# A change to a kernel

A Trainium2 kernel in Tile. Each change is traced through the code before it is run; then its result is given, and at the end why.

## The inputs

From the reference program:

~~~python
D_MODEL = 1024
BATCH = 1
SEQ = 512
DEPTH = 2
GRID_W = 64
CTX_LEN = 256
HEAD_DIM = 64
ATTN_DIM = D_MODEL // 2
N_Q_HEADS = ATTN_DIM // HEAD_DIM
N_KV_HEADS = N_Q_HEADS // 4
Q_PER_KV = N_Q_HEADS // N_KV_HEADS
KV_DIM = N_KV_HEADS * HEAD_DIM
GMLP_DIM = D_MODEL - ATTN_DIM
GMLP_GROUP_DIM = 128
N_GMLP_GROUPS = GMLP_DIM // GMLP_GROUP_DIM
CHUNK = 128
MIX_DIM = ATTN_DIM + GMLP_DIM
IN_DIM = ATTN_DIM + 2 * KV_DIM + 2 * GMLP_DIM
FF_DIM = 4 * D_MODEL
Q_BLOCK = 128
ROPE_THETA = 10000.0
EPS = 1e-6
N_MOD = 6
kernel_name = "hybrid_gmlp_gqa_prefix_dit"
_drawn_inputs = setup_inputs
def setup_inputs(seed: int = 0) -> dict:
    key = jax.random.key(seed)
    ks = jax.random.split(key, 17)
    f32 = jnp.float32
    nrm = lambda k, shape, s: (jax.random.normal(k, shape, f32) * s)
    gain = lambda k, shape: 1.0 + 0.02 * jax.random.normal(k, shape, f32)
    return {
        "x": nrm(ks[0], (BATCH, SEQ, D_MODEL), 1.0),
        "c": nrm(ks[1], (BATCH, D_MODEL), 1.0),
        "ctx": nrm(ks[2], (BATCH, CTX_LEN, D_MODEL), 1.0),
        "c_ctx": nrm(ks[3], (D_MODEL,), 1.0),
        "w_mod": nrm(ks[4], (DEPTH, D_MODEL, N_MOD * D_MODEL), D_MODEL ** -0.5),
        "b_mod": nrm(ks[5], (DEPTH, N_MOD * D_MODEL), 0.02),
        "norm1_g": gain(ks[6], (DEPTH, D_MODEL)),
        "w_in": nrm(ks[7], (DEPTH, D_MODEL, IN_DIM), D_MODEL ** -0.5),
        "q_norm_g": gain(ks[8], (DEPTH, HEAD_DIM)),
        "k_norm_g": gain(ks[9], (DEPTH, HEAD_DIM)),
        "gmlp_norm_g": gain(ks[10], (DEPTH, GMLP_DIM)),
        "w_spatial": nrm(ks[11], (DEPTH, N_GMLP_GROUPS, CHUNK, CHUNK), CHUNK ** -0.5),
        "b_spatial": gain(ks[12], (DEPTH, N_GMLP_GROUPS, CHUNK)),
        "w_out": nrm(ks[13], (DEPTH, MIX_DIM, D_MODEL), MIX_DIM ** -0.5),
        "norm2_g": gain(ks[14], (DEPTH, D_MODEL)),
        "w_ff1": nrm(ks[15], (DEPTH, D_MODEL, FF_DIM), D_MODEL ** -0.5),
        "w_ff2": nrm(ks[16], (DEPTH, FF_DIM, D_MODEL), FF_DIM ** -0.5),
    }
def setup_inputs(seed=0):
    import zlib
    import numpy as np
    out = dict(_drawn_inputs(seed))
    spreads = {}
    factors = {'ctx': 3.367,
     'norm1_g': 4.145,
     'q_norm_g': 8.0,
     'k_norm_g': 8.0,
     'gmlp_norm_g': 7.095,
     'b_spatial': 7.271,
     'norm2_g': 2.863}
    for name, (base, spread) in spreads.items():
        noise = np.random.default_rng([zlib.crc32(name.encode()), seed]).standard_normal(out[name].shape)
        drawn = base * np.exp(spread * noise) if base else spread * noise
        out[name] = __import__('jax').numpy.asarray(drawn.astype(out[name].dtype))
    for name, factor in factors.items():
        out[name] = (out[name] * factor).astype(out[name].dtype)
    return out
~~~

## The kernel

This version passes the check below. Parts that the changes do not touch are left out, as marked.

~~~python
from contextlib import ExitStack, nullcontext
import numpy as np
import concourse.bass as bass
import concourse.tile as tile
from concourse import mybir
from concourse._compat import with_exitstack
F32 = mybir.dt.float32
F32R = mybir.dt.float32r
I32 = mybir.dt.int32
AF = mybir.ActivationFunctionType
ALU = mybir.AluOpType
AX = mybir.AxisListType
D = 1024
KT = 8
SEQ = 512
CTX = 256
T = SEQ + CTX
DEPTH = 2
HD = 64
EPS = 1e-6
GELU_A = 0.044715
GELU_S = GELU_A * float(np.sqrt(2.0 / np.pi))
PK1 = {"c": (0, 8), "cc": (8, 16), "bmod": (16, 112), "ng": (112, 144), "gn": (144, 152), "ident": (152, 280), "sel": (280, 312)}
PK2 = {"qg": (0, 64), "kg": (64, 128), "bs": (128, 640)}
LATE = (3, None)
PAR = {"KF": 1, "XO": 1, "MS": 3, "KB": 6, "S0": 200.0, "S2": 1.0, "BK": 1, "CS": 0, "S1": 2400.0, "NS": 2, "CX": 0,
       "FM0": 'DA', "FM1": '', "FC": 7, "MP": [0, 1], "YC": [0, 1], "YK": [0], "RM": {}, "WP": ['out1', 'out0'],
       "QP": [1], "R1": [1], "R2": [1], "SK": [0], "VG": [], "VL": [0], "LP": {}, "SQ": 0, "CL": 0, "MQ": 0,
       "FG0": [[0, 1], [2, 3]], "FG1": [[0, 1], [2], [3]], "QK0": 10000.0, "QK1": 9300.0, "TURN0": 3600.0,
       "TURN1": 5800.0, "G0": 13600.0, "G1": 22100.0, "T0": 6600.0, "T1": 7000.0, "TC": 1000.0, "PV0": 3100.0,
       "PV1": 9800.0, "NC": 21600.0, "REL": 4100.0, "MV": 260.0, "NP": 14, "P0": 1600.0, "P1": 3400.0, "PC": 1300.0,
       "N001": 3500.0, "N010": 1800.0, "N011": 2000.0, "N101": 2600.0, "N110": 2000.0, "N111": 3900.0}
def once(fn):
    left = [fn]
    return lambda: left.pop()() if left else None
class Flow:
    def __init__(self):
        self.vt = 0.0
        self.todo = []
        self.n = 0
        self.fillers = []
        self.busy = False
    def defer(self, delay, fn):
        self.n += 1
        self.todo.append((self.vt + delay, self.n, fn))
        self.todo.sort(key=lambda e: e[:2])
    def tick(self, ns=0.0):
        self.vt += ns
        if self.busy:
            return
        self.busy = True
        while self.todo and self.todo[0][0] <= self.vt:
            self.todo.pop(0)[2]()
        self.busy = False
    def fill(self, until):
        while self.vt < until:
            if not self.fillers:
                nxt = min([until] + [e[0] for e in self.todo])
                self.vt = max(self.vt, nxt)
            else:
                try:
                    if next(self.fillers[0]) == "wait":
                        nxt = min([until] + [e[0] for e in self.todo])
                        self.vt = max(self.vt, nxt)
                except StopIteration:
                    self.fillers.pop(0)
            self.tick()
    def fill0(self, until):
        while self.vt < until:
            self.vt = max(self.vt, min([until] + [e[0] for e in self.todo]))
            self.tick()
    def step(self):
        while self.fillers:
            try:
                if next(self.fillers[0]) != "wait":
                    break
                return
            except StopIteration:
                self.fillers.pop(0)
        self.tick()
    def drain(self):
        while self.todo:
            self.fill(self.todo[0][0] + 1e-6)
    def run_fillers(self):
        while self.fillers:
            self.fill(self.vt + 1.0)
FILL0 = "mmoooooooomomom.mom.mom.mom.mo.oo"
EARLY = [f"A{i}" for i in range(7, 3, -1)] + [f"B{i}" for i in range(7)] + ["C0", "C1"] + [f"A{i}" for i in range(7, 3, -1)]
PLAN = (("w0", "w1", "x0", "kv", "A0", "u2", "A1", "A2", "x1", "B0", "B1", "B2"),
        ("u0", "u3", "A0", "A1", "kv", "u1", "u2", "B0", "B1"))
def block_order():
    o = []
    mod = lambda j: [("mod", 0, j, kb) for kb in range(0, 4, 1 if j < 4 else 2)]
    tok = lambda l, g: [("tok", l, g, kb) for kb in range(2)]
    for l in range(DEPTH):
        if l == 0:
            o += mod(0) + mod(2) + tok(0, 0)[:1] + mod(1) + mod(3) + [("ctx",)] * (not PAR["XO"]) + tok(0, 0)[1:] + [("ctx",)] * PAR["XO"]
        else:
            o += tok(l, 0)
        for s in PLAN[l]:
            if s[0] in "uw":
                o.append(("u", l, int(s[1])))
            elif s in ("A0", "B0"):
                o += tok(l, 3 if s == "A0" else 4)
        o += tok(l, 1) + tok(l, 2)
        if LATE[l] is not None:
            o.append(("u", l, LATE[l]))
        if l == 0:
            o += mod(4) + mod(5)
            rest = mod(6) + mod(7) + mod(8) + mod(9) + mod(10) + mod(11)
            n = 0
            for c in FILL0:
                if c == "m":
                    o.append(rest.pop(0))
                elif c == "o":
                    if n % 4 == 0:
                        o.append(("out", 0, 0, n // 4))
                    n += 1
            o += rest
        else:
            o += [("out", l, 0, nb) for nb in range(4)]
        o += [("out", l, 1, nb) for nb in range(4)]
        o += [("ff1", l, m) for m in range(4)]
        for ch in range(8):
            if ch < 7:
                o.append(("ff1", l, ch * 4 + 4))
            o += [("ff2", l, ch, nb) for nb in range(4)]
            if ch < 7:
                o += [("ff1", l, ch * 4 + 4 + i) for i in range(1, 4)]
    return o
@with_exitstack
def trunk(ctx: ExitStack, tc: tile.TileContext, xT, pk1, pk2, rope, wsT, w_mod, w_tok, w_u, w_out, w_ff1, w_ff2, outT):
    nc = tc.nc
    vec, act, pe, pool_e = nc.vector, nc.scalar, nc.tensor, nc.gpsimd
    fl = Flow()
    const = ctx.enter_context(tc.tile_pool(name="const", bufs=1))
    units = ctx.enter_context(tc.tile_pool(name="units", bufs=1))
    ring = ctx.enter_context(tc.tile_pool(name="ring", bufs=1))
    tmp = ctx.enter_context(tc.tile_pool(name="tmp", bufs=1))
    psum = ctx.enter_context(tc.tile_pool(name="psum", bufs=1, space=bass.MemoryType.PSUM))
    seq = [0]
    def nm(s):
        seq[0] += 1
        return f"{s}_{seq[0]}"
    def unit(tag, shape, dt=F32R):
        return units.tile(shape, dt, tag=tag, name=nm(tag))
    def tw(shape, dt=F32):
        return tmp.tile(shape, dt, tag="w", name=nm("w"), bufs=3)
    def tsm(shape, dt=F32):
        return tmp.tile(shape, dt, tag="s", name=nm("s"), bufs=3)
    def tk(shape, dt=F32R):
        return tmp.tile(shape, dt, tag="k", name=nm("k"), bufs=1)
    def small(n, dt=F32, tag="m", bufs=9):
        return tmp.tile([128, n], dt, tag=tag, name=nm(tag), bufs=bufs)
    def pa():
        return psum.tile([128, 1024], F32, tag="a", name=nm("pa"), bufs=2)
    def pb(shape=(128, 512)):
        return psum.tile(list(shape), F32, tag="b", name=nm("pb"), bufs=2)
    def pt(shape=(128, 512)):
        return psum.tile(list(shape), F32, tag="t", name=nm("pt"), bufs=2)
    def mm(out, a, b, start, stop, n):
        pe.matmul(out, a, b, start=start, stop=stop)
        fl.vt += max(n / 2.4, 113.0) + 3.0
    def split(hi, lo, src, eng=None):
        act.copy(hi, src)
        (eng or vec).tensor_tensor(out=lo, in0=src, in1=hi.bitcast(F32), op=ALU.subtract)
    order = block_order()
    dram = {"mod": w_mod, "tok": w_tok, "u": w_u, "out": w_out, "ff1": w_ff1, "ff2": w_ff2}
    state = {"pos": 0, "live": 0, "freed": 0}
    ready = []
    RING = 4
    held = []
    def convert():
        if held:
            split(*held.pop(0))
    def pump():
        while state["live"] < RING and state["pos"] < len(order):
            key = order[state["pos"]]
            if key == ("ctx",):
                for i in range(4):
                    nc.sync.dma_start(X[i][:, :, SEQ:T], xT[i][:, :, SEQ:T])
                state["pos"] += 1
                continue
            src = dram[key[0]]
            for i in key[1:]:
                src = src[i]
            early = EARLY[state["pos"]] if state["pos"] < len(EARLY) else None
            if early:
                raw = unit(early, [128, 1024], F32)
            elif key[0] == "mod":
                two = [ring.tile([128, 1024], F32, tag=t, name=nm(t), bufs=RING) for t in ("hi", "lo")]
                for i in range(2):
                    nc.sync.dma_start(two[i], w_mod[0, key[2], key[3] + i])
                ready.append((key, *two))
                state["pos"] += 1
                state["live"] += 1
                continue
            else:
                raw = ring.tile([128, 1024], F32, tag="raw", name=nm("raw"), bufs=2)
            nc.sync.dma_start(raw, src)
            if key[0] == "mod":
                ready.append((key, raw, None))
                state["pos"] += 1
                continue
            hi = ring.tile([128, 1024], F32R, tag="hi", name=nm("hi"), bufs=RING)
            lo = ring.tile([128, 1024], F32R, tag="lo", name=nm("lo"), bufs=RING)
            if held is None:
                split(hi, lo, raw, pool_e if "%s%d" % key[:2] in PAR["WP"] else vec)
            else:
                held.append((hi, lo, raw))
            ready.append((key, hi, lo))
            state["pos"] += 1
            state["live"] += 1
    def settle():
        state["live"] -= state["freed"]
        state["freed"] = 0
        pump()
    def take(*key):
        if not ready:
            settle()
        k, hi, lo = ready.pop(0)
        assert k == key, (k, key)
        return hi, lo
    def release(n=1):
        state["freed"] += n
        fl.defer(PAR["REL"], settle)
    def rsqrt(v, n, l=0):
        if l:
            y = small(n)
            pool_e.tensor_tensor(out=y, in0=v, in1=mhalf[:, 0:n], op=ALU.pow)
            return y
        yi = small(n, I32)
        vec.tensor_scalar(yi, v.bitcast(I32), -0.5, 1595932665.0, op0=ALU.mult, op1=ALU.add)
        y = yi.bitcast(F32)
        t, r = small(n), small(n)
        vec.tensor_tensor(out=t, in0=y, in1=y, op=ALU.mult)
        vec.scalar_tensor_tensor(out=t, in0=t, scalar=-0.703952253, in1=v, op0=ALU.mult, op1=ALU.mult)
        vec.scalar_tensor_tensor(out=y, in0=t, scalar=1.681914091, in1=y, op0=ALU.add, op1=ALU.mult)
        vec.tensor_tensor(out=t, in0=y, in1=y, op=ALU.mult)
        vec.tensor_tensor(out=r, in0=t, in1=v, op=ALU.mult)
        vec.tensor_scalar(t, r, 0.375, -1.25, op0=ALU.mult, op1=ALU.add)
        vec.tensor_tensor(out=t, in0=t, in1=r, op=ALU.mult)
        vec.scalar_tensor_tensor(out=y, in0=t, scalar=1.875, in1=y, op0=ALU.add, op1=ALU.mult)
        return y
    c1 = const.tile([128, 312], F32, name="c1")
    nc.sync.dma_start(c1, pk1)
    P1 = lambda k: c1[:, PK1[k][0]:PK1[k][1]]
    ident = P1("ident")
    ones = const.tile([128, 128], F32, name="ones")
    pool_e.memset(ones, 1.0)
    mhalf = const.tile([128, 8], F32, name="mhalf")
    pool_e.memset(mhalf, -0.5)
    X = [unit(f"X{i}", [128, 2, T], F32) for i in range(4)]
# ... lines 254 to 256 left out
    sc = const.tile([128, 8, 2], F32, name="silu")
    cin = c1[:, 0:16].rearrange("p (c k) -> p k c", c=2)
    act.activation(sc, cin, AF.Tanh, scale=0.5)
    vec.scalar_tensor_tensor(out=sc, in0=sc, scalar=1.0, in1=cin, op0=ALU.add, op1=ALU.mult)
    vec.tensor_scalar_mul(sc, sc, 0.5)
    S32 = const.tile([128, 8, 32], F32, name="S32")
    vec.tensor_copy(S32.rearrange("p k (r c) -> p k r c", c=2), sc.unsqueeze(2).broadcast_to([128, 8, 16, 2]))
    modT = [const.tile([128, 48, 2], F32, name=f"modT{l}") for l in range(DEPTH)]
    Amod = [[const.tile([128, 8, 2], F32, name=f"A{l}{w}") for w in range(2)] for l in range(DEPTH)]
    def mod_chunk(l, j, lag=1200.0):
        ps = pb()
        ns = PAR["NS"] if j < 4 else 4
        rows = ns * 32
        for kb in range(0, 4, ns // 2):
# ... lines 271 to 282 left out
        def fin():
            p4 = pt((128, 4, 2))
            for a in range(4):
                pe.matmul(p4[a * 32:a * 32 + 32], P1("sel")[0:rows], tr[0:rows].rearrange("p (m a i) -> p a m i", m=4, a=4)[:, a, :, 0:2], start=True, stop=True)
            mod_store(l, j, p4)
# ... lines 288 to 292 left out
    def mod_wide(l):
        raw = tk([128, 2, 512], F32)
        def load(i):
            j, k = divmod(i, KT)
            if j < 12:
                (nc.gpsimd if PAR["MQ"] else nc.sync).dma_start(raw[:, k % 2, :], w_mod[l, j, k // 2][:, (k % 2) * 512:(k % 2) * 512 + 512])
        load(0)
        for j in range(12):
# ... lines 301 to 332 left out
            if nc_ == 1:
                yield
    def mod_store(l, j, src, nc_=2):
        b0 = PK1["bmod"][0] + l * 48 + j * 4
        vec.tensor_tensor(out=modT[l][:, j * 4:j * 4 + 4, 0:nc_], in0=src, in1=c1[:, b0:b0 + 4].unsqueeze(2).broadcast_to([128, 4, nc_]), op=ALU.add)
        if j // 2 in (1, 4):
            w, k0 = (0 if j // 2 == 1 else 1), (j % 2) * 4
            g0 = PK1["ng"][0] + (l * 2 + w) * 8 + k0
            vec.scalar_tensor_tensor(out=Amod[l][w][:, k0:k0 + 4, 0:nc_], in0=modT[l][:, j * 4:j * 4 + 4, 0:nc_], scalar=1.0,
                                     in1=c1[:, g0:g0 + 4].unsqueeze(2).broadcast_to([128, 4, nc_]), op0=ALU.add, op1=ALU.mult)
    cx = kv0 = None
    ET = mybir.EngineType
    EN = {"D": ET.DVE, "P": ET.PE, "A": ET.Activation, "G": ET.Pool}
    def region(name):
        e = PAR["RM"].get(name, "")
        return tc.manual_schedule(engines={EN[c] for c in e}) if e else nullcontext()
    def run(gen):
        for _ in gen:
            fl.tick()
    class Norm:
        def __init__(self, l, w, off, n, cond):
            self.l, self.w, self.off, self.n, self.cond = l, w, off, n, cond
            self.acc = None
            self.tagn = 1 << (2 * l + w)
        def step(self, k):
            off, n = self.off, self.n
            if k == 0:
                tg = "acc0" if off == 0 else "acc1"
                self.acc = tmp.tile([128, n], F32, tag=tg, name=nm(tg), bufs=1)
                act.activation(self.acc, xk(0)[:, off:off + n], AF.Square)
                return
            sq = (tw if self is cx and PAR['SQ'] else tsm)([128, n])
            act.activation(sq, xk(k)[:, off:off + n], AF.Square)
            eng = pool_e if k < 7 and PAR["NP"] & self.tagn or self is cx else vec
            eng.tensor_tensor(out=self.acc, in0=self.acc, in1=sq, op=ALU.add)
# ... lines 368 to 382 left out
        def diag(self, r):
            nt = self.n // 128
            self.dg = tw([128, nt, 128])
            vec.tensor_copy(self.dg, r.unsqueeze(2).broadcast_to([128, nt, 128]))
        def bcast(self):
            self.bc = pt()
            for t in range(self.n // 128):
                pe.transpose(self.bc[:, t * 128:t * 128 + 128], self.dg[:, t, :], ident)
        def apply(self, h, ks=range(KT), between=None):
            l, w, off, n, cond = self.l, self.w, self.off, self.n, self.cond
            B = lambda k: modT[l][:, w * 24 + k, cond:cond + 1]
            def low(k, t):
                (pool_e if k % 2 < PAR['LP'].get('%d%d%d' % (l, w, off // 256), 0) else vec).scalar_tensor_tensor(out=h[k][:, 1, off:off + n], in0=t, scalar=B(k), in1=h[k][:, 0, off:off + n].bitcast(F32), op0=ALU.add, op1=ALU.subtract)
# ... lines 396 to 406 left out
        def finish_later(self, h, d1=None):
            def one():
                self.sums()
                fl.defer(d1 or PAR["N1%d%d" % (self.l, self.w)], two)
            def two():
                self.bcast()
                self.apply(h)
            fl.defer(PAR["N0%d%d" % (self.l, self.w)], one)
    class TokProj:
        def __init__(self, l, grp, h, npair, sink):
            self.h, self.npair, self.sink, self.left = h, npair, sink, npair
            self.key = ("tok", l, grp)
            self.wb = {}
            self.early = PAR["BK"] == 1 and kv0 is None
        def passes(self, k):
            if k // 4 not in self.wb:
                self.wb[k // 4] = take(*self.key, k // 4)
            hi, lo = self.wb[k // 4]
            c = slice((k % 4) * 256, (k % 4 + 1) * 256)
            hk = self.h[k]
            return lambda ts: ((hk[:, 0, ts], hi[:, c]), (hk[:, 0, ts], lo[:, c]), (hk[:, 1, ts], hi[:, c]))
        def bank(self, tp):
            ps = (pt if self.early else pb)((128, 2, 256))
            self.left -= 1
            for t in range(2):
                ts = slice((tp * 2 + t) * 128, (tp * 2 + t + 1) * 128)
                for k in range(KT):
                    for i, (a, b) in enumerate(self.passes(k)(ts)):
                        mm(ps[:, t, :], a, b, k == 0 and i == 0, k == KT - 1 and i == 2, 256)
                    if k % 4 == 3:
                        if self.left == 0 and t == 1:
                            release()
                        fl.tick()
            self.sink(tp, ps)
            fl.tick()
        def wide(self, ks=range(KT)):
            if 0 in ks:
                self.left -= 2
                self.ps = [pa().rearrange("p (t n) -> p t n", t=2) for _ in range(2)]
            for k in ks:
                for t in range(4):
                    ts = slice(t * 128, t * 128 + 128)
                    for i, (a, b) in enumerate(self.passes(k)(ts)):
                        mm(self.ps[t // 2][:, t % 2, 0:256], a, b, k == 0 and i == 0, k == KT - 1 and i == 2, 256)
                fl.tick()
            if KT - 1 in ks:
                for tp in range(2):
                    self.sink(tp, self.ps[tp][:, :, 0:256])
    DENSE = {0: ((0, 384), (384, 384)), 1: ((0, 512),)}
    def fm_mms(dst, pairs, off, n):
        tot, i = 3 * len(pairs), 0
        for whi, wlo, rhi, rlo in pairs:
            for a, b in ((whi, rhi), (whi, rlo), (wlo, rhi)):
                mm(dst, a, b[:, off:off + n], i == 0, i == tot - 1, n)
                i += 1
    def w8(wb, R):
        whi, wlo = wb
        return [(whi[:, k * 128:k * 128 + 128], wlo[:, k * 128:k * 128 + 128], R[k][:, 0, :], R[k][:, 1, :]) for k in range(KT)]
    def w4(wb, m, R):
        whi, wlo = wb
        o = (m % 2) * 128
        return [(whi[:, k * 256 + o:k * 256 + o + 128], wlo[:, k * 256 + o:k * 256 + o + 128], R[k][:, 0, :], R[k][:, 1, :]) for k in range(4)]
    def consts(l):
        k2 = const.tile([128, 640], F32, tag="k2", name=nm("k2"))
# ... lines 471 to 474 left out
        G = const.tile([128, 2, 2, 4, 64], F32, tag="G", name=nm("G"))
# ... lines 476 to 482 left out
        wr = ring.tile([128, 512], F32, tag="raw", name=nm("raw"), bufs=2)
        nc.sync.dma_start(wr, wsT[l])
        ws = const.tile([128, 2, 512], F32R, tag="ws", name=nm("ws"))
        split(ws[:, 0, :], ws[:, 1, :], wr)
        vec.tensor_scalar_mul(P2("bs"), P2("bs"), 0.5)
        gnh = const.tile([128, 4], F32, tag="gnh", name=nm("gnh"))
# ... lines 489 to 491 left out
    def layer(l, h, nxt, K, kv=None, kv0=0):
        last = l == DEPTH - 1
        TQ = SEQ if last else T
        NP = TQ // 256
        dense = DENSE[l]
        nd, dn = len(dense), dense[0][1]
        P2, G, ws, gnh = K
        kA = unit("B0", [128, 2, T])
        kB = unit("B1", [128, 2, T])
        V = unit("B2", [128, 6, 2, 128])
        Q = []
        def qk(ps4, tp, nh, which):
            sq = tsm([128, 2, nh, 64])
            act.activation(sq, ps4, AF.Square)
            ss = small(2 * nh)
            vec.tensor_reduce(out=ss.rearrange("p (a b) -> p a b", b=nh), in_=sq, axis=AX.X, op=ALU.add)
            t1 = tw([128, 2, nh, 64])
            if tp < 2:
                bcast = lambda a: a.unsqueeze(2).broadcast_to([128, 2, nh, a.shape[-1]])
                vec.tensor_tensor(out=t1, in0=ps4, in1=bcast(G[:, which, 0, tp * 2:tp * 2 + 2, :]), op=ALU.mult)
                t2 = tsm([128, 2, nh, 64])
                for hf in range(2):
                    o, i = slice(hf * 32, hf * 32 + 32), slice(32 - hf * 32, 64 - hf * 32)
                    vec.tensor_tensor(out=t2[:, :, :, o], in0=ps4[:, :, :, i], in1=bcast(G[:, which, 1, tp * 2:tp * 2 + 2, o]), op=ALU.mult)
                (pool_e if l in PAR['R1'] else vec).tensor_tensor(out=t1, in0=t1, in1=t2, op=ALU.add)
            else:
                g = P2(("qg", "kg")[which]).unsqueeze(1).unsqueeze(1).broadcast_to([128, 2, nh, 64])
                vec.tensor_tensor(out=t1, in0=ps4, in1=g, op=ALU.mult)
            vec.tensor_scalar(ss, ss, 1.0 / HD, EPS, op0=ALU.mult, op1=ALU.add)
            r = rsqrt(ss, 2 * nh, l)
            (pool_e if l in PAR['R2'] else vec).tensor_tensor(out=t1, in0=t1, in1=r.rearrange("p (a b) -> p a b", b=nh).unsqueeze(3).broadcast_to([128, 2, nh, 64]), op=ALU.mult)
            return t1
        def stack(t1, nh, which):
            stk = tk([128, 2, nh, 192 if which else 128])
            act.copy(stk[:, :, :, 0:64], t1)
            (pool_e if l in PAR['SK'] else vec).tensor_tensor(out=stk[:, :, :, 64:128], in0=t1, in1=stk[:, :, :, 0:64].bitcast(F32), op=ALU.subtract)
            if which:
                act.copy(stk[:, :, :, 128:192], t1)
            return stk
        def turn(stk, tp, plan):
            for dst, hs in plan:
                p = pt()
                for i, (hh, c0) in enumerate(hs):
                    for t in range(2):
                        o = i * 256 + t * 128
                        pe.transpose(p[:, o:o + 128], stk[:, t, hh, c0:c0 + 128].bitcast(F32), ident)
                act.copy(dst[:, :, tp * 256:tp * 256 + 256], p.rearrange("p (h t) -> p h t", h=2))
            fl.vt += 110.0 * 4 * len(plan)
        turns = []
        def turned(t1, nh, which, tp, plan):
            late = []
            @once
            def one():
                stk = stack(t1, nh, which)
                late.append(once(lambda: turn(stk, tp, plan)))
                fl.defer(PAR["TURN%d" % l], late[0])
            def all_of_it():
                one()
                late[0]()
            turns.append(all_of_it)
            fl.defer(PAR["QK%d" % l], one)
        def sink_kv(tp, ps):
            t1 = qk(ps[:, :, 0:128].rearrange("p t (h d) -> p t h d", d=64), tp, 2, 1)
            vps = ps[:, :, 128:256].rearrange("p t (h d) -> p t h d", d=64)
            vd = V[:, tp * 2:tp * 2 + 2]
            act.copy(vd[:, :, :, 0:64], vps)
            vec.tensor_tensor(out=vd[:, :, :, 64:128], in0=vps, in1=vd[:, :, :, 0:64].bitcast(F32), op=ALU.subtract)
            turned(t1, 2, 1, tp, [(kA, [(0, 0), (1, 0)]), (kB, [(0, 64), (1, 64)])])
        def sink_q(grp):
            def f(tp, ps):
                if tp == 0:
                    for f_ in mixes if grp else ():
                        f_()
                    if not grp:
                        for f_ in mixes[0:NP]:
                            f_()
                        for g in range(2):
                            split_gm(g, f"G{g}", pool_e)
                    Q.extend(unit(f"B{3 + grp * 2 + i}", [128, 2, T]) for i in range(2))
                t1 = qk(ps.rearrange("p t (h d) -> p t h d", d=64), tp, 4, 0)
                turned(t1, 4, 0, tp, [(Q[grp * 2 + i], [(2 * i, 0), (2 * i + 1, 0)]) for i in range(2)])
            return f
        if kv is None:
            kv = TokProj(l, 0, h, 3, None)
        kv.sink = sink_kv
        with region('kv%d' % l):
            kv.wide(range(kv0, KT))
        U = [unit(f"C{i}", [128, 2, T], F32) for i in range(2)]
        def gelu2(dst, src, shape):
            t = tsm(shape)
            act.activation(t, src, AF.Square)
            vec.scalar_tensor_tensor(out=t, in0=t, scalar=1.0 / GELU_A, in1=src, op0=ALU.add, op1=ALU.mult)
            act.activation(t, t, AF.Tanh, scale=GELU_S)
            if dst is None:
                dst = t
            vec.scalar_tensor_tensor(out=dst, in0=t, scalar=1.0, in1=src, op0=ALU.add, op1=ALU.mult)
            return dst
        upart = {}
        def u_part(m, part):
            off, n = ((0, SEQ), (SEQ, CTX))[part]
            if part == 0:
                upart[m] = take("u", l, m)
            ps = (pt if PAR["BK"] == 2 and m and not part else pb)()[:, 0:n]
            fm_mms(ps, w8(upart[m], h), off, n)
            if part:
                release()
            fl.tick()
            gelu2(U[m // 2][:, m % 2, off:off + n], ps, [128, n])
        def u_tile(m):
            wb = take("u", l, m)
            ps = pb() if nd == 1 and m < 2 else pa()
            for i, (off, n) in enumerate(dense):
                fm_mms(ps[:, i * 512:i * 512 + n], w8(wb, h), off, n)
                if i == nd - 1:
                    release()
                fl.tick()
                u, src = U[m // 2][:, m % 2, off:off + n], ps[:, i * 512:i * 512 + n]
                if m == LATE[l]:
                    v = gelu2(None, src, [128, n])
                    pool_e.tensor_tensor(out=u, in0=v, in1=u, op=ALU.mult)
                else:
                    gelu2(u, src, [128, n])
        mixes = []
        def sink_g(gp):
            def f(tp, ps):
                v = gelu2(None, ps.rearrange("p t n -> p (t n)"), [128, 512])
                st = small(24, tag="bn", bufs=2).rearrange("p (a b) -> p a b", b=6)
                mv = small(8, tag="mv", bufs=2).rearrange("p (a b) -> p a b", b=2)
                for i in range(4):
                    vec.bn_stats(out=st[:, i, :], in_=v[:, i * 128:i * 128 + 128])
                    vec.bn_aggr(out=mv[:, i, :], in_=st[:, i, :])
                ve = small(4)
                vec.tensor_scalar(ve, mv[:, :, 1], 4 * EPS, None, op0=ALU.add)
                r = rsqrt(ve, 4, l)
                for i in range(4):
                    (pool_e if l in PAR['VG'] else vec).tensor_scalar(v[:, i * 128:i * 128 + 128], v[:, i * 128:i * 128 + 128], mv[:, i, 0:1], r[:, i:i + 1], op0=ALU.subtract, op1=ALU.mult)
                if len(mixes) > 1:
                    mixes[-2]()
                vg = unit(("B5", "B6")[len(mixes) % 2], [128, 2, 512])
                split(vg[:, 0, :], vg[:, 1, :], v, pool_e if l in PAR['VL'] else vec)
                @once
                def mixing():
                    mx = pt((128, 2, 256))
                    for g in range(2):
                        for t in range(2):
                            c = slice(t * 256 + g * 128, t * 256 + g * 128 + 128)
                            w = slice((gp * 2 + g) * 128, (gp * 2 + g) * 128 + 128)
                            for i, (a, b) in enumerate(((0, 0), (0, 1), (1, 0))):
                                mm(mx[:, g, t * 128:t * 128 + 128], vg[:, a, c], ws[:, b, w], i == 0, i == 2, 128)
                    u = U[gp][:, :, tp * 256:tp * 256 + 256]
                    e = tsm([128, 2, 256])
                    for g in range(2):
                        G_ = gp * 2 + g
                        to = u if G_ == LATE[l] else e
                        vec.scalar_tensor_tensor(out=to[:, g, :].rearrange("p (t q) -> p t q", t=2), in0=mx[:, g, :].rearrange("p (t q) -> p t q", t=2),
                                                 scalar=gnh[:, G_:G_ + 1], in1=P2("bs")[:, G_ * 128:G_ * 128 + 128].unsqueeze(1).broadcast_to([128, 2, 128]),
                                                 op0=ALU.mult, op1=ALU.add)
                    gs = [g for g in range(2) if gp * 2 + g != LATE[l]]
                    gs = slice(gs[0], gs[-1] + 1)
                    pool_e.tensor_tensor(out=u[:, gs], in0=e[:, gs], in1=u[:, gs], op=ALU.mult)
                mixes.append(mixing)
                fl.defer(PAR["G%d" % l], mixing)
            return f
        GM = []
        def split_gm(g, home, eng):
            gm = unit(home, [128, 2, T])
            src = U[g // 2][:, g % 2, 0:TQ]
            act.copy(gm[:, 0, 0:TQ], src)
            eng.tensor_tensor(out=gm[:, 1, 0:TQ], in0=src, in1=gm[:, 0, 0:TQ].bitcast(F32), op=ALU.subtract)
            GM.append(gm)
        with region('proj%d' % l):
            gproj = {}
            for s in PLAN[l]:
                if s[0] == "u":
                    u_tile(int(s[1]))
                elif s[0] in "wx":
                    u_part(int(s[1]), "wx".index(s[0]))
                elif s == "kv":
                    kv.bank(2)
                else:
                    gp = "AB".index(s[0])
                    if s[1] == "0":
                        gproj[gp] = TokProj(l, 3 + gp, h, NP, sink_g(gp))
                    gproj[gp].bank(int(s[1]))
        with region('q%d' % l):
            for g in range(2):
                qp = TokProj(l, 1 + g, h, NP, sink_q(g))
                for tp in range(NP):
                    qp.bank(tp)
            if LATE[l] is not None:
                u_tile(LATE[l])
        def make_gm():
            for g in range(2, 4):
                split_gm(g, f"A{g}", pool_e if g > 2 or l == 0 else vec)
        def gate(i, m, off, n, src):
            for a, b, cond in ((0, SEQ, 0), (SEQ, T, 1)):
                s, e = max(a, off), min(b, off + n)
                if s < e:
                    xs = xk(m)[:, s:e]
                    vec.scalar_tensor_tensor(out=xs, in0=src[:, s - off:e - off], scalar=modT[l][:, i * 8 + m, cond:cond + 1], in1=xs, op0=ALU.mult, op1=ALU.add)
        def proj4(keys, R, i, passes, bank, post=None, gates=None):
            wbs = {}
            for pi, parts in enumerate(passes):
# ... lines 695 to 714 left out
        def attn_tile(j, blk, hh, qt, st):
# ... lines 716 to 751 left out
            def third():
                if hh == 0:
                    st["mix"] = tmp.tile([128, 256], F32, tag="mix", name=nm("mix"), bufs=1)
# ... lines 755 to 766 left out
                t = tmp.tile([64, 256], F32, tag="pv", name=nm("pv"), bufs=1)
                act.copy(t, o[64:128, 0:256])
                vec.tensor_tensor(out=mix[hh * 64:hh * 64 + 64, :], in0=o[0:64, 0:256], in1=t, op=ALU.add)
                if hh == 1:
                    vec.tensor_tensor(out=mix, in0=o[:, 256:512], in1=mix, op=ALU.mult)
                    b = slice(blk * 256, blk * 256 + 256)
                    split(Q[j][:, 0, b], Q[j][:, 1, b], mix, pool_e if l in PAR['QP'] else vec)
                    done[ctxq] += 1
            fl.defer(PAR["T%d" % l] if not ctxq else PAR["TC"], second)
        def attention(blks, period):
            goal = fl.vt
            for j in range(4):
                for f in turns[0:3 + NP * (1 + j // 2)]:
                    f()
                for blk in blks:
                    st = {}
                    for hh in range(2):
                        for qt in range(2):
                            attn_tile(j, blk, hh, qt, st)
                            fl.tick()
                            if last:
                                goal += period
                                fl.fill(goal)
                            else:
                                goal = max(goal, fl.vt) + period
                                fl.step()
                                fl.fill0(goal)
        def gm_out():
            make_gm()
            yield from proj4(("out", l, 0), GM, 2, [dense], "b")
        def mods(js):
            for j in js:
                yield from mod_chunk(0, j)
        def mixed(a, b):
            for c in FILL0:
                if c == ".":
                    yield "wait"
                else:
                    next(a if c == "o" else b)
                    yield
            yield from a
            yield from b
# ... lines 809 to 815 left out
        h2, held = [], []
        def finish2(nr):
            if not h2:
                h2.extend(unit(f"A{k}", [128, 2, T]) for k in range(8))
            nr.finish_later(h2)
        def outpost(m, off):
            nr = n2[off]
            nr.step(m)
            if m == 7:
                if done[0] == 8:
                    finish2(nr)
                else:
                    held.append(nr)
        fl.fillers = [gm_out(), proj4(("out", l, 1), Q, 2, [[p[0:2]] for p in order2], "b", outpost, gates)]
# ... lines 830 to 841 left out
        H = {}
        def relu2(m, src, off, n):
            hd = H[m]
            r = tw([128] + list(src.shape[1:]))
            act.activation(r, src, AF.Relu)
            hi = hd[:, 0, off:off + n]
            lo = hd[:, 1, off:off + n]
            if len(src.shape) == 3:
                hi, lo = (a.rearrange("p (a b) -> p a b", a=src.shape[1]) for a in (hi, lo))
            act.activation(hi, r, AF.Square)
            vec.tensor_tensor(out=r, in0=r, in1=r, op=ALU.mult)
            vec.tensor_tensor(out=lo, in0=r, in1=hi.bitcast(F32), op=ALU.subtract)
# ... lines 854 to 893 left out
        def more(n=1):
            for _ in range(n):
                if wide is not None:
                    next(wide, None)
        def steady(chs):
            for ch in chs:
# ... lines 900 to 902 left out
                R = [H.pop(ch * 4 + kk) for kk in range(4)]
# ... lines 904 to 911 left out
                    def post(m, off):
                        nr = n1[off]
                        nr.step(m)
                        if m == 7:
                            if not nxt:
                                nxt.extend(unit(f"A{k}", [128, 2, T]) for k in range(8))
                            nr.finish_later(nxt, None if off == 0 else PAR["NC"])
# ... lines 919 to 926 left out
        ET = mybir.EngineType
        eng = {"": (), "D": {ET.DVE}, "PD": {ET.PE, ET.DVE}, "P": {ET.PE}, "DQ": {ET.DVE, ET.Pool}, "DA": {ET.DVE, ET.Activation}, "DAG": {ET.DVE, ET.Activation, ET.Pool}, "A": {ET.Activation}, "AG": {ET.Activation, ET.Pool}, "DG": {ET.DVE, ET.Pool}, "G": {ET.Pool}, "PDA":{ET.PE, ET.DVE, ET.Activation}}[PAR["FM%d" % l]]
# ... lines 929 to 972 left out
    ET = mybir.EngineType
    MSS = {1: {ET.PE}, 2: {ET.PE, ET.Activation}, 3: {ET.PE, ET.DVE}, 4: {ET.PE, ET.DVE, ET.Activation}}
# ... lines 975 to 981 left out
    held = None
# ... lines 983 to 987 left out
_ORDER = ["xT", "pk1", "pk2", "rope", "wsT", "w_mod", "w_tok", "w_u", "w_out", "w_ff1", "w_ff2"]
def _layout(x, c, ctx, c_ctx, w_mod, b_mod, norm1_g, w_in, q_norm_g, k_norm_g, gmlp_norm_g, w_spatial, b_spatial,
            w_out, norm2_g, w_ff1, w_ff2):
    A = lambda a: np.asarray(a)
    C = np.ascontiguousarray
    f = np.float32
    L = DEPTH
# ... lines 995 to 999 left out
    o["pk1"] = C(np.concatenate([col(A(c)[0]), col(c_ctx), col(b_mod), col(ng), col(gmlp_norm_g), np.eye(128, dtype=f), np.tile(np.eye(32, dtype=f), (4, 1))], axis=1))
# ... lines 1001 to 1004 left out
    cl = np.tile(np.arange(64, dtype=f), SEQ // 64)
    inv = (10000.0 ** (-np.arange(16, dtype=f) / 16)).astype(f)
    ang = np.stack([r[:, None] * inv, cl[:, None] * inv], axis=1).astype(f).reshape(4, 128, 32)
    o["rope"] = C(np.stack([np.cos(ang), np.sin(ang)]).astype(f).transpose(2, 0, 1, 3))
    o["wsT"] = C(A(w_spatial).transpose(0, 3, 1, 2).reshape(L, 128, 512))
    o["w_mod"] = C(A(w_mod).reshape(L, 4, 2, 128, 12, 512).transpose(0, 4, 1, 3, 2, 5).reshape(L, 12, 4, 128, 1024))
    w = A(w_in)
    wq = w[:, :, 0:512].reshape(L, D, 8, 64)[..., perm].reshape(L, D, 512)
    wk = w[:, :, 512:640].reshape(L, D, 2, 64)[..., perm].reshape(L, D, 128)
    wt = np.concatenate([wk, w[:, :, 640:768], wq, w[:, :, 1280:1792]], axis=2)
    o["w_tok"] = C(wt.reshape(L, 2, 4, 128, 5, 256).transpose(0, 4, 1, 3, 2, 5).reshape(L, 5, 2, 128, 1024))
    o["w_u"] = C(w[:, :, 768:1280].reshape(L, 8, 128, 4, 128).transpose(0, 3, 2, 1, 4).reshape(L, 4, 128, 1024))
    wo = A(w_out).reshape(L, 2, 4, 128, 4, 256).transpose(0, 1, 4, 3, 2, 5).reshape(L, 2, 4, 128, 1024)
    o["w_out"] = C(wo[:, ::-1])
    o["w_ff1"] = C(A(w_ff1).reshape(L, 8, 128, 32, 128).transpose(0, 3, 2, 1, 4).reshape(L, 32, 128, 1024))
    o["w_ff2"] = C(A(w_ff2).reshape(L, 8, 4, 128, 4, 256).transpose(0, 1, 4, 3, 2, 5).reshape(L, 8, 4, 128, 1024))
    return o
def kernel(**inputs):
    import concourse.bacc as _bacc
# ... lines 1024 to 1027 left out
    for name in _ORDER:
        a = lay[name]
        arrays[f"in_{name}"] = a
        args.append(nc.dram_tensor(f"in_{name}", a.shape, mybir.dt.from_np(a.dtype), kind="ExternalInput").ap())
    out = nc.dram_tensor("out_T", (8, 128, SEQ), F32, kind="ExternalOutput").ap()
# ... lines 1033 to 1038 left out
~~~

## The check

Each version is built for the chip and then run in the instruction-level simulator with its race detector on. The run must end, and the outputs must be finite and agree with the reference within bounds. A version can fail by a data race, a semaphore race, a deadlock, NaN or inf, wrong values, a read of memory that it has not written, or a refusal by the build. The simulator fills memory that was never written with NaN and refuses most reads of bytes that still belong to an earlier tile. Tile gives a tile its slot at its first write; tiles of one tag take their slots in the order in which the code first writes them, while other ready work may be reordered; a deadlock over slots is found when the kernel is built.

## Change 1, to the kernel above

~~~diff
--- before.py
+++ after.py
@@ -28,7 +28,7 @@
        "QP": [1], "R1": [1], "R2": [1], "SK": [0], "VG": [], "VL": [0], "LP": {}, "SQ": 0, "CL": 0, "MQ": 0,
        "FG0": [[0, 1], [2, 3]], "FG1": [[0, 1], [2], [3]], "QK0": 10000.0, "QK1": 9300.0, "TURN0": 3600.0,
        "TURN1": 5800.0, "G0": 13600.0, "G1": 22100.0, "T0": 6600.0, "T1": 7000.0, "TC": 1000.0, "PV0": 3100.0,
-       "PV1": 9800.0, "NC": 21600.0, "REL": 4100.0, "MV": 260.0, "NP": 14, "P0": 1600.0, "P1": 3400.0, "PC": 1300.0,
+       "PV1": 9800.0, "NC": 12000.0, "REL": 4100.0, "MV": 260.0, "NP": 14, "P0": 1600.0, "P1": 3400.0, "PC": 1300.0,
        "N001": 3500.0, "N010": 1800.0, "N011": 2000.0, "N101": 2600.0, "N110": 2000.0, "N111": 3900.0}
 def once(fn):
     left = [fn]
@@ -86,12 +86,12 @@
             self.fill(self.vt + 1.0)
 FILL0 = "mmoooooooomomom.mom.mom.mom.mo.oo"
 EARLY = [f"A{i}" for i in range(7, 3, -1)] + [f"B{i}" for i in range(7)] + ["C0", "C1"] + [f"A{i}" for i in range(7, 3, -1)]
-PLAN = (("w0", "w1", "x0", "kv", "A0", "u2", "A1", "A2", "x1", "B0", "B1", "B2"),
-        ("u0", "u3", "A0", "A1", "kv", "u1", "u2", "B0", "B1"))
+PLAN = (("w0", "w1", "x0", "kv", "x1", "G0", "u2", "G1", "G2"),
+        ("u0", "u3", "u1", "kv", "G0", "u2", "G1"))
 def block_order():
     o = []
     mod = lambda j: [("mod", 0, j, kb) for kb in range(0, 4, 1 if j < 4 else 2)]
-    tok = lambda l, g: [("tok", l, g, kb) for kb in range(2)]
+    tok = lambda l, g: [("tok", l, b) for b in ((0, 1), (2, 3, 4, 5), (6, 7, 8, 9))[g]]
     for l in range(DEPTH):
         if l == 0:
             o += mod(0) + mod(2) + tok(0, 0)[:1] + mod(1) + mod(3) + [("ctx",)] * (not PAR["XO"]) + tok(0, 0)[1:] + [("ctx",)] * PAR["XO"]
@@ -100,9 +100,9 @@
         for s in PLAN[l]:
             if s[0] in "uw":
                 o.append(("u", l, int(s[1])))
-            elif s in ("A0", "B0"):
-                o += tok(l, 3 if s == "A0" else 4)
-        o += tok(l, 1) + tok(l, 2)
+            elif s == "G0":
+                o += tok(l, 2)
+        o += tok(l, 1)
         if LATE[l] is not None:
             o.append(("u", l, LATE[l]))
         if l == 0:
@@ -168,13 +168,13 @@
     dram = {"mod": w_mod, "tok": w_tok, "u": w_u, "out": w_out, "ff1": w_ff1, "ff2": w_ff2}
     state = {"pos": 0, "live": 0, "freed": 0}
     ready = []
-    RING = 4
+    RING = 5
     held = []
     def convert():
         if held:
             split(*held.pop(0))
     def pump():
-        while state["live"] < RING and state["pos"] < len(order):
+        while state["live"] < (RING if held is None else 4) and state["pos"] < len(order):
             key = order[state["pos"]]
             if key == ("ctx",):
                 for i in range(4):
@@ -415,7 +415,7 @@
     class TokProj:
         def __init__(self, l, grp, h, npair, sink):
             self.h, self.npair, self.sink, self.left = h, npair, sink, npair
-            self.key = ("tok", l, grp)
+            self.key = ("tok", l)
             self.wb = {}
             self.early = PAR["BK"] == 1 and kv0 is None
         def passes(self, k):
@@ -452,6 +452,28 @@
             if KT - 1 in ks:
                 for tp in range(2):
                     self.sink(tp, self.ps[tp][:, :, 0:256])
+    class TokWide:
+        def __init__(self, l, b0, h, npair, sink):
+            self.l, self.b0, self.h, self.npair, self.sink = l, b0, h, npair, sink
+            self.wb = []
+        def bank(self, tp):
+            ps = pa().rearrange("p (t n) -> p t n", t=2)
+            for kb in range(4):
+                if tp == 0:
+                    self.wb.append(take("tok", self.l, self.b0 + kb))
+                hi, lo = self.wb[kb]
+                for t in range(2):
+                    ts = slice((tp * 2 + t) * 128, (tp * 2 + t + 1) * 128)
+                    for k2 in range(2):
+                        k = kb * 2 + k2
+                        hk, c = self.h[k], slice(k2 * 512, k2 * 512 + 512)
+                        for i, (a, b) in enumerate(((hk[:, 0, ts], hi[:, c]), (hk[:, 0, ts], lo[:, c]), (hk[:, 1, ts], hi[:, c]))):
+                            mm(ps[:, t, :], a, b, k == 0 and i == 0, k == KT - 1 and i == 2, 512)
+                    if t and tp == self.npair - 1:
+                        release()
+                    fl.tick()
+            self.sink(tp, ps)
+            fl.tick()
     DENSE = {0: ((0, 384), (384, 384)), 1: ((0, 512),)}
     def fm_mms(dst, pairs, off, n):
         tot, i = 3 * len(pairs), 0
@@ -557,20 +579,14 @@
             act.copy(vd[:, :, :, 0:64], vps)
             vec.tensor_tensor(out=vd[:, :, :, 64:128], in0=vps, in1=vd[:, :, :, 0:64].bitcast(F32), op=ALU.subtract)
             turned(t1, 2, 1, tp, [(kA, [(0, 0), (1, 0)]), (kB, [(0, 64), (1, 64)])])
-        def sink_q(grp):
-            def f(tp, ps):
-                if tp == 0:
-                    for f_ in mixes if grp else ():
-                        f_()
-                    if not grp:
-                        for f_ in mixes[0:NP]:
-                            f_()
-                        for g in range(2):
-                            split_gm(g, f"G{g}", pool_e)
-                    Q.extend(unit(f"B{3 + grp * 2 + i}", [128, 2, T]) for i in range(2))
-                t1 = qk(ps.rearrange("p t (h d) -> p t h d", d=64), tp, 4, 0)
+        def sink_q(tp, ps):
+            if tp == 0:
+                for f_ in mixes:
+                    f_()
+                Q.extend(unit(f"B{3 + i}", [128, 2, T]) for i in range(4))
+            for grp in range(2):
+                t1 = qk(ps[:, :, grp * 256:grp * 256 + 256].rearrange("p t (h d) -> p t h d", d=64), tp, 4, 0)
                 turned(t1, 4, 0, tp, [(Q[grp * 2 + i], [(2 * i, 0), (2 * i + 1, 0)]) for i in range(2)])
-            return f
         if kv is None:
             kv = TokProj(l, 0, h, 3, None)
         kv.sink = sink_kv
@@ -612,9 +628,9 @@
                 else:
                     gelu2(u, src, [128, n])
         mixes = []
-        def sink_g(gp):
-            def f(tp, ps):
-                v = gelu2(None, ps.rearrange("p t n -> p (t n)"), [128, 512])
+        def sink_g(gp, tp, v):
+            if True:
+                v = v.rearrange("p t n -> p (t n)")
                 st = small(24, tag="bn", bufs=2).rearrange("p (a b) -> p a b", b=6)
                 mv = small(8, tag="mv", bufs=2).rearrange("p (a b) -> p a b", b=2)
                 for i in range(4):
@@ -625,9 +641,9 @@
                 r = rsqrt(ve, 4, l)
                 for i in range(4):
                     (pool_e if l in PAR['VG'] else vec).tensor_scalar(v[:, i * 128:i * 128 + 128], v[:, i * 128:i * 128 + 128], mv[:, i, 0:1], r[:, i:i + 1], op0=ALU.subtract, op1=ALU.mult)
-                if len(mixes) > 1:
-                    mixes[-2]()
-                vg = unit(("B5", "B6")[len(mixes) % 2], [128, 2, 512])
+                if len(mixes) > 3:
+                    mixes[-4]()
+                vg = unit(f"B{3 + len(mixes) % 4}", [128, 2, 512])
                 split(vg[:, 0, :], vg[:, 1, :], v, pool_e if l in PAR['VL'] else vec)
                 @once
                 def mixing():
@@ -651,16 +667,12 @@
                     pool_e.tensor_tensor(out=u[:, gs], in0=e[:, gs], in1=u[:, gs], op=ALU.mult)
                 mixes.append(mixing)
                 fl.defer(PAR["G%d" % l], mixing)
-            return f
-        GM = []
-        def split_gm(g, home, eng):
-            gm = unit(home, [128, 2, T])
-            src = U[g // 2][:, g % 2, 0:TQ]
-            act.copy(gm[:, 0, 0:TQ], src)
-            eng.tensor_tensor(out=gm[:, 1, 0:TQ], in0=src, in1=gm[:, 0, 0:TQ].bitcast(F32), op=ALU.subtract)
-            GM.append(gm)
+        def sink_gates(tp, ps):
+            vs = [gelu2(None, ps[:, :, gp * 256:gp * 256 + 256], [128, 2, 256]) for gp in range(2)]
+            for gp in range(2):
+                sink_g(gp, tp, vs[gp])
         with region('proj%d' % l):
-            gproj = {}
+            gproj = TokWide(l, 6, h, NP, sink_gates)
             for s in PLAN[l]:
                 if s[0] == "u":
                     u_tile(int(s[1]))
@@ -669,20 +681,21 @@
                 elif s == "kv":
                     kv.bank(2)
                 else:
-                    gp = "AB".index(s[0])
-                    if s[1] == "0":
-                        gproj[gp] = TokProj(l, 3 + gp, h, NP, sink_g(gp))
-                    gproj[gp].bank(int(s[1]))
+                    gproj.bank(int(s[1]))
         with region('q%d' % l):
-            for g in range(2):
-                qp = TokProj(l, 1 + g, h, NP, sink_q(g))
-                for tp in range(NP):
-                    qp.bank(tp)
+            qp = TokWide(l, 2, h, NP, sink_q)
+            for tp in range(NP):
+                qp.bank(tp)
             if LATE[l] is not None:
                 u_tile(LATE[l])
+        GM = []
         def make_gm():
-            for g in range(2, 4):
-                split_gm(g, f"A{g}", pool_e if g > 2 or l == 0 else vec)
+            for g in range(4):
+                gm = unit(f"A{g}", [128, 2, T])
+                src = U[g // 2][:, g % 2, 0:TQ]
+                act.copy(gm[:, 0, 0:TQ], src)
+                (pool_e if g > 1 else vec).tensor_tensor(out=gm[:, 1, 0:TQ], in0=src, in1=gm[:, 0, 0:TQ].bitcast(F32), op=ALU.subtract)
+                GM.append(gm)
         def gate(i, m, off, n, src):
             for a, b, cond in ((0, SEQ, 0), (SEQ, T, 1)):
                 s, e = max(a, off), min(b, off + n)
@@ -776,7 +789,7 @@
         def attention(blks, period):
             goal = fl.vt
             for j in range(4):
-                for f in turns[0:3 + NP * (1 + j // 2)]:
+                for f in turns:
                     f()
                 for blk in blks:
                     st = {}
@@ -1012,7 +1025,8 @@
     wq = w[:, :, 0:512].reshape(L, D, 8, 64)[..., perm].reshape(L, D, 512)
     wk = w[:, :, 512:640].reshape(L, D, 2, 64)[..., perm].reshape(L, D, 128)
     wt = np.concatenate([wk, w[:, :, 640:768], wq, w[:, :, 1280:1792]], axis=2)
-    o["w_tok"] = C(wt.reshape(L, 2, 4, 128, 5, 256).transpose(0, 4, 1, 3, 2, 5).reshape(L, 5, 2, 128, 1024))
+    rows2 = lambda a, n: a.reshape(L, D // 128 // n, n, 128, a.shape[-1]).transpose(0, 1, 3, 2, 4).reshape(L, D // 128 // n, 128, 1024)
+    o["w_tok"] = C(np.concatenate([rows2(wt[:, :, 0:256], 4), rows2(wt[:, :, 256:768], 2), rows2(wt[:, :, 768:1280], 2)], axis=1))
     o["w_u"] = C(w[:, :, 768:1280].reshape(L, 8, 128, 4, 128).transpose(0, 3, 2, 1, 4).reshape(L, 4, 128, 1024))
     wo = A(w_out).reshape(L, 2, 4, 128, 4, 256).transpose(0, 1, 4, 3, 2, 5).reshape(L, 2, 4, 128, 1024)
     o["w_out"] = C(wo[:, ::-1])
~~~

### Trace

1. The hunks in order.
 - `PAR["NC"]`: 21600 to 12000, the delay of one Norm's `two`.
 - `PLAN`, `tok` and `block_order`: gate blocks become `("tok", l, 6..9)`, q blocks 2..5, kv blocks 0..1.
 - `RING` 4 to 5: tags `hi` and `lo`. `pump` limits to 4 while `held` is not None.
 - `TokProj.key` loses its group. New `TokWide` uses PSUM tag `a`.
 - `sink_q` handles both groups: `Q` on B3..B6, two `t1` of tag `w` per bank.
 - `sink_g` and `sink_gates`: two `v` of tag `s`; `vg` on B3..B6 with a distance of four.
 - `GM`: all four on A0..A3; tags G0 and G1 go.
 - `attention`: all `turns` run at each j.
 - `_layout`: `w_tok` becomes (L, 10, 128, 1024).

2. Layout against reader. `rows2(wt[:, :, 0:256], 4)` reshapes to (L, 2, 4, 128, 256), transposes to (L, 2, 128, 4, 256) and flattens to 1024 columns. TokProj slices `(k % 4) * 256` of block `k // 4`, which agrees. `rows2(wt[:, :, 256:768], 2)` gives four blocks of two k-tiles by 512, and TokWide slices `k2 * 512` with `k = kb * 2 + k2`. The order of `wt` is k, v, q, gate, so q occupies 2..5 and gates 6..9. `TokWide(l, 2, ...)` and `TokWide(l, 6, ...)` match. Indexing `src = src[i]` now takes two indices and leaves [128, 1024].

3. Does `take` meet the keys in `order`? Layer 0 orders tok 0 and 1, u0, u1, tok 6..9, u2, tok 2..5, u3. The code takes kv, w0, w1, then G0 takes 6..9, u2, q takes 2..5, LATE u3. Layer 1 orders tok 0, 1, u0, u3, u1, tok 6..9, u2, tok 2..5; the plan takes the same sequence. The assertion holds. A `take` under key `("tok", ...)` in left-out lines cannot be seen.

4. Ring occupancy. At G0 of layer 0, u0 and u1 were released in x0 and x1, kv twice in `kv.bank(2)` (`left` 3, minus 2, minus 1 is 0). Four gate blocks stay live through G1 and G2, and u2 is taken between: five. With a limit of 4, `ready.pop(0)` would find an empty list; `RING = 5` admits it once `held` is None. `held = None` stands after the function definitions; its exact place among the `layer` calls is in left-out lines. The `hi` and `lo` tags have bufs=RING=5, and `live` drops only by `release`, called after the last matmul on a block, so no sixth tile is written ahead of a reader. `release` runs four times, at `t and tp == npair - 1`. The q phase holds four, then u3 follows the releases.

5. Space. `hi` and `lo` each gain 4096 bytes per partition, 8192 together. G0 and G1 of [128, 2, 768] F32R took 6144 each, 12288 together. The printed sum shrinks by 4096 bytes, if no unseen line uses those tags.

6. PSUM of TokWide. `pa()` is two banks; `ps[:, t, :]` is 512 fp32, one full bank per t. The order is t=0 k=0,1, then t=1 k=0,1, then kb=1. Are the two accumulation groups open together harmful? The Trainium skill's PSUM page says the clearing matmul covers only its own 2 KiB bank, and each t has its own, with start only at `k == 0 and i == 0`. The partial sums survive. Two `a` slots alternate between banks, and each sink's reads precede the reuse in code order.

7. Tag `s`, three slots. `sink_gates` holds v0 and v1. A forced `mixes[-4]()` inside `sink_g` needs `e`, the third slot, released by the Pool multiply. For gp=1, v0 is already consumed by `split`. No fourth simultaneous tile appears.

8. `vg` reuse, layer 0, six mixings. tp0: B3, B4; tp1: B5, B6. At tp2, len 4 forces `mixes[0]` (reader of B3) before B3; len 5 forces `mixes[1]` before B4. `sink_q` at tp 0 runs every mixing before `Q` takes B3..B6. Layer 1 has four, without reuse. The early raw tiles on B3..B6 belong to the first blocks; the mod chunks and the kv split read them before G0.

9. Does a mixing read U before it is written? G0's gp=1 mixing reads `U[1][:, 0]`, written by u2 after G0. It is deferred 13600. u2 costs 48 matmuls of 163 ns, about 7.8 us, and its last tick comes at that mark. Could a deferred callback inflate `vt` by 5.8 us? A kv turn adds 880, a pending mixing about 1.4 us; the printed sums stay short. In layer 1 u2 costs about 5.2 us against 22100. Forcing begins only at G2 or `sink_q`, both after u2. `U[1][:, 1]` in layer 0 is first written by the mixings (`to = u`), all run before `u_tile(3)` multiplies into it.

10. Tag `w`, three slots. `sink_q` makes two `t1` per bank. A bank is 48 matmuls of 216.3 ns, 10384 ns, and QK0 is 10000, so the last tick of the next bank runs both `one`s before the next pair is written. QK1 of 9300 does too. The third kv pair's `one` falls in G0 (2.8 us for x1 plus 10.4 us).

11. Tag `k`, one slot. Both `one`s of a bank now run in the same tick: stack A writes the slot, stack B wants it, and turn A, the reader that frees it, comes 3600 ns later in the code. Does this lock? Turn A needs only stack A, `ident` and a `t` bank; `t` tiles come in code order, and nothing between depends on stack B. The transposes, on another engine than the blocked copy, can be scheduled ahead of it, and no manual region is active: `"RM": {}` makes `region` a nullcontext. At the next sink the pair needs one unused `w` slot and t1 A's slot, freed by stack A. At the following sink t1 B's slot is needed, freed by stack B, which turn A (already traced) permits. No cycle.

12. `turns` in attention: `for f in turns: f()` runs `one` then `late[0]` for each, both guarded by `once`; an entry already turned does nothing. All of Q and kA, kB therefore precede the first tile. `Q[grp * 2 + i]` keeps its old head assignment.

13. GM on A0..A3. These slots hold `h`, last read in the printed lines by q and `u_tile(3)`, both before `gm_out` calls `make_gm`. `h2` takes A0..A7 no earlier than `m == 7` of the second filler, after `gm_out` is exhausted. The C0 and C1 tiles stay unmodified until then in the printed lines. Whether attn_tile uses A0 or A1 is left out, so nothing is concluded there.

14. Engine legality. `gelu2` reads `ps[:, :, gp*256:...]`, [128, 2, 256], as one PSUM input beside SBUF `t` on the Vector engine. The Pool engine touches only SBUF, `v`, `vg`, `e`, `U`, `gm` among others. `t.rearrange` merges contiguous dims, so column `t * 256 + g * 128` in `mixing` agrees with it.

15. `NC`: `two` comes earlier, shortening the hold on `dg` and putting the ctx columns of `nxt` sooner ahead of `kv.bank(2)`. Its inputs come from `sums`, which runs before it is deferred. Part of apply is left out.

16. Weighing: no printed line gives a fault. The riskiest access is the second `stk` in tag `k` written before turn A in the code; the independence of turn A closes it. Next are the five ring blocks, closed by `RING = 5`, and GM on A0 and A1, closed for the printed users. The version is expected to pass, with remaining doubt on unseen users of A0, A1, G0 and G1.

Verdict before the run: it passes the check (chance of passing: 82 in 100).

### Result

The version passed the check.

## Why change 1 passed

A near version deadlocked:

~~~text
DeadlockException: Deadlock detected!
Tile k_1695_9845 (needed by I-9846, InstTensorCopy from kernel.py::548) is waiting for a slot of tag 'k' of pool 'tmp' (bufs=1); all of that tag's slots are held by k_1682_9802.
Tile pa_1728_9970 (needed by I-9971, InstMatmult from kernel.py::162) is waiting for a slot of tag 'a' of pool 'psum' (bufs=2); all of that tag's slots are held by pa_1709_9900, pa_1718_9940.
Tile w_1711_9907 (needed by I-9909, InstActivation from kernel.py::743) is waiting for a slot of tag 'w' of pool 'tmp' (bufs=3); all of that tag's slots are held by w_1685_9809, w_1690_9823, w_1700_9867.
[cut]
~~~

From that version to this one:

~~~diff
--- before.py
+++ after.py
@@ -561,5 +561,5 @@
             fl.vt += 110.0 * 4 * len(plan)
         turns = []
-        def turned(t1, nh, which, tp, plan, need=0):
+        def turned(t1, nh, which, tp, plan):
             late = []
             @once
@@ -571,5 +571,5 @@
                 one()
                 late[0]()
-            turns.append((need, all_of_it))
+            turns.append(all_of_it)
             fl.defer(PAR["QK%d" % l], one)
         def sink_kv(tp, ps):
@@ -587,5 +587,5 @@
             for grp in range(2):
                 t1 = qk(ps[:, :, grp * 256:grp * 256 + 256].rearrange("p t (h d) -> p t h d", d=64), tp, 4, 0)
-                turned(t1, 4, 0, tp, [(Q[grp * 2 + i], [(2 * i, 0), (2 * i + 1, 0)]) for i in range(2)], grp)
+                turned(t1, 4, 0, tp, [(Q[grp * 2 + i], [(2 * i, 0), (2 * i + 1, 0)]) for i in range(2)])
         if kv is None:
             kv = TokProj(l, 0, h, 3, None)
@@ -790,7 +790,6 @@
             goal = fl.vt
             for j in range(4):
-                for need, f in turns:
-                    if need <= j // 2:
-                        f()
+                for f in turns:
+                    f()
                 for blk in blks:
                     st = {}
~~~

The place most easily broken is the single slot of tag `k`. `sink_q` gives each bank two `t1`, so two stacks want that slot, and their turns must be written in the code in the order of the stacks. Both stacks of a bank may stand before the first turn, as step 11 traces, but the turn that frees the slot must take its `t` tiles before the turn of the next stack takes its own. `for f in turns:` followed by `f()` keeps this: it forces every entry in creation order, group 0 then group 1 of each `tp`.

The near version skipped entries with `if need <= j // 2`. At j = 0 it forced group 0 of the last bank past a group 1 entry already stacked. The message has `k_1695_9845` waiting for the slot held by `k_1682_9802`. By counting names, `k_1682` is likely group 1 of tp 0 in layer 1 and `k_1695` group 0 of tp 1. The turn of `k_1695` then takes its `pt()` tiles earlier in the code than the turn of `k_1682`. Tiles of one tag are first written in code order, as the check's text states, so the turn that frees `k` waits on the turn that needs it. The waits on `a` and `w` are likely consequences in attention, whose lines are partly left out; the message is cut. Tile found this while building, so no program existed.

On a chip. No chip run of this version is shown, and a pass in the simulator leaves that open.

The trace in hindsight. Step 11 decided it: it took tag `k` with one slot and noted that "`t` tiles come in code order", which is the rule behind the near version's deadlock. Step 12 covered the loop only through the `once` guards and the data; it did not observe that forcing in list order is what keeps the `k` and `t` orders in agreement, so the central protection was reached only in part. Steps 4, 13 and 15 rested partly on left-out lines. The pass settles, for the simulator, the doubts about users of A0, A1, G0 and G1, the place of `held = None`, and the shorter `NC`.

To carry over. When a change makes two producers share a one-slot tag, check that every path forcing their deferred consumers, including loops that skip some entries, writes them in the order in which the slot and the consumers' own tag are taken.
